# Layer with convolution, neighbourhood and latent attention, gating and PEER experts

A Trainium2 kernel in Tile, and a series of changes to it. Each change is traced through the code, then its result is given.

The kernel holds 256 tokens in two residual tiles `X[0]` and `X[1]` and streams weights through matmul groups, while Python generators (`Gen`) interleave evacuations, transposes and elementwise work with the matmuls. SBUF halves come from `H(i, key)`: for `i >= 8` two neighbouring halves share one 4096-column tile and one slot, so `H(8, "sp")` and `H(9, "sp")` follow `H(8, "sub")` and `H(9, "sub")` under one tag. In the expert stage, `g_gen` writes dense gates to the DRAM tile `b.scratch`, and `r_gen` reads them back for the dense tokens. `sparse` serves the last 64 tokens, `X[1][64:128]`, by gathering rows of `u_rows` and `v_rows` and summing into `Y()`, and `join` puts both parts together. Dependencies tracked per tile order the engines and DMAs, while `drain` and `done` order the generators as the code is traced.

## The inputs

The reference program's inputs, by name, type and shape:

~~~text
x: float32 [1, 256, 2048]
w_in: float32 [1, 2048, 5120]
w_dw: float32 [1, 31, 1024]
b_dw: float32 [1, 1024]
conv_ln_g: float32 [1, 1024]
conv_ln_b: float32 [1, 1024]
rpb: float32 [1, 16, 15, 31]
w_out: float32 [1, 2048, 2048]
w_up: float32 [1, 2048, 8192]
w_down: float32 [1, 8192, 2048]
pre_mix_g: float32 [1, 2048]
post_mix_g: float32 [1, 2048]
pre_mlp_g: float32 [1, 2048]
post_mlp_g: float32 [1, 2048]
positions_2: int32 [1, 256]
g_norm1_2: float32 [1, 2048]
w_in_2: float32 [1, 2048, 9280]
g_q_a_2: float32 [1, 512]
w_uq_2: float32 [1, 512, 16, 192]
g_kv_a_2: float32 [1, 512]
w_ukv_2: float32 [1, 512, 16, 256]
sgu_ln_g_2: float32 [1, 2048]
sgu_ln_b_2: float32 [1, 2048]
w_spatial_2: float32 [1, 8, 128, 128]
b_spatial_2: float32 [1, 8, 128]
b_gate_2: float32 [1, 4096]
w_out_2: float32 [1, 2048, 2048]
g_norm2_2: float32 [1, 2048]
w_peer_q_2: float32 [1, 2048, 8, 256]
peer_keys_2: float32 [1, 8, 2, 128, 128]
peer_u_2: float32 [1, 16384, 2048]
peer_v_2: float32 [1, 16384, 2048]
g_final_2: float32 [2048]
~~~

## The kernel

This version passes the check below. Parts that the changes do not touch are left out, as marked.

~~~python
import numpy as np
import concourse.bass as bass
import concourse.tile as tile
from concourse import mybir
FT = mybir.dt.float32
FR = mybir.dt.float32r
H16 = mybir.dt.float16
I32 = mybir.dt.int32
U32 = mybir.dt.uint32
AF = mybir.ActivationFunctionType
OP = mybir.AluOpType
AX = mybir.AxisListType
D = 2048
T = 256
LOOK = 3
JLOOK = 2
NRAW = 3
NSPL = 4
MASKED = -1e30
GSCALE = 4096.0
class Gen:
    def __init__(self, it, rate=1.0):
        self.it, self.rate, self.count, self.done, self.acc, self.new = it, rate, 0, False, 0.0, True
# ... lines 24 to 31 left out
    def upto(self, n):
        while not self.done and self.count < n:
            self.step()
    def drain(self):
        while not self.done:
            self.step()
def later(it, n=1):
    for _ in range(n):
        yield
    yield from it
class Piece:
    pass
class Builder:
    def __init__(self, nc, tc, d, pool, psum, dump=None, upto=None):
        self.nc, self.tc, self.d, self.dump, self.last_phase = nc, tc, d, dump or {}, upto
        self.ps = [psum.tile([128, 512], FT, name=f"ps{i}") for i in range(8)]
        self.pool, self.halves = pool, {}
        self.raw = [pool.tile([128, 2048], FT, name=f"raw{i}") for i in range(NRAW)]
        self.whi = [pool.tile([128, 1024], FR, name=f"whi{i}") for i in range(NSPL)]
        self.wlo = [pool.tile([128, 1024], FR, name=f"wlo{i}") for i in range(NSPL)]
        self.cst = pool.tile([128, CST_N], FT, name="cst")
        self.vec = pool.tile([128, VEC_N], FT, name="vec")
        self.st = pool.tile([128, 96], FT, name="st")
        self.misc = pool.tile([128, 960], FT, name="misc")
# ... lines 56 to 64 left out
    def H(self, i, key, dt=FT):
        s, n = (i // 2, 4096) if i >= 8 else (10 + i, 2048)
        if self.halves.get(s, (None,))[0] != key:
            self.halves[s] = key, self.pool.tile([128, n], dt, name=f"s{s}_{key}", tag=f"s{s}")
        o = 2048 * (i % 2) if i >= 8 else 0
        return self.halves[s][1][:, o:o + 2048]
    def full(self, i, key, dt=FT):
        self.H(i, key, dt)
        return self.halves[i // 2][1]
# ... lines 74 to 80 left out
    def bank(self):
        b = self.ps[self.spare + self.bk % 4]
        self.bk += 1
        return b
    def dbg(self, name, ap):
        if name in self.dump:
            self.nc.gpsimd.dma_start(self.dump[name], ap)
    def start(self, it, rate=1.0, new=True):
        g = it if isinstance(it, Gen) else Gen(it, rate)
        g.new = new
        self.gens.append(g)
        return g
    def tick(self, weight=1.0):
        for g in list(self.gens):
# ... lines 95 to 101 left out
            if g.done:
                self.gens.remove(g)
    def split(self, hi, lo, src, scale=None, engine=None):
        nc = self.nc
        if scale is None:
# ... lines 107 to 111 left out
    def rsqrt(self, out, ss, n, eps):
        nc = self.nc
        k = out.shape[-1]
        nc.vector.tensor_scalar(out, ss, 1.0 / n, eps, op0=OP.mult, op1=OP.add)
        nc.gpsimd.tensor_tensor(out, out, self.neg_half[:, :k], op=OP.pow)
# ... lines 117 to 177 left out
    def weights(self, p):
        if p.extra is None:
            return self.whi[p.ring % NSPL], self.wlo[p.ring % NSPL]
        t = self.H(p.extra, "head", FR)
        return t[:, 0:1024], t[:, 1024:2048]
# ... lines 183 to 202 left out
    def jit(self, i):
        if i < len(self.pieces) and self.pieces[i].pre:
            self.pieces[i].pre(self.pieces[i])
# ... lines 206 to 271 left out
CST = {"ident": 128, "tri": 128, "tril": 128, "freq": 32, "iota": 128, "one": 4, "neg": 4}
VEC = {"pre_mix_g": 16, "pre_mlp_g": 16, "g_norm1": 16, "g_norm2": 16, "gq": 4, "gkv": 4, "w_dw": 248,
       "b_dw": 8, "ln_g": 8, "ln_b": 8, "b_sp": 8}
CST_N, VEC_N = sum(CST.values()), sum(VEC.values())
def at(table, name):
    o = 0
    for k, n in table.items():
        if k == name:
            return o, n
        o += n
def main(b):
    nc, d = b.nc, b.d
    V, A, G, PE = nc.vector, nc.scalar, nc.gpsimd, nc.tensor
    def C(name):
        o, n = at(CST, name)
        return b.cst[:, o:o + n]
    def W(name):
        o, n = at(VEC, name)
        return b.vec[:, o:o + n]
    ident = C("ident")
    b.neg_half = C("neg")
    H = b.H
    X = [H(h, "x")[:, :] for h in range(2)]
    def v3(ap, n):
        return ap.rearrange("p (c t) -> p c t", c=n)
    def act_pair(key, hi, lo):
        def at(c, n=None):
            out = []
# ... lines 300 to 304 left out
    def lhs_of(pair, order=None):
        return (lambda c: pair(order[c])) if order else pair
# ... lines 307 to 310 left out
    def load_xT(q):
        nc.sync.dma_start(xraw[q // 4][:, q % 4 * 512:q % 4 * 512 + 512], d["xT"][:, q * 512:q * 512 + 512])
# ... lines 313 to 323 left out
    def first_split():
        for q in range(8):
            for c in range(2 * q, 2 * q + 2):
                b.split(*pair1(c), v3(xraw[c // 8][:, :], 8)[:, c % 8], g0[:, c:c + 1])
            yield
# ... lines 329 to 346 left out
    def load_cst():
        nc.sync.dma_start(b.cst, d["cst"])
        gs["norm0"] = b.start(first_norm())
    def load_x(q):
        h, k = divmod(q, 4)
        nc.sync.dma_start(X[h][:, k * 512:k * 512 + 512], d["x"][h * 128:h * 128 + 128, k * 512:k * 512 + 512])
# ... lines 353 to 358 left out
    def uT(j):
        return H(6 + j, "u")[:, :1144].rearrange("p (c t) -> p c t", c=4)
    def acc():
        return v3(H(8, "conv")[:, :], 8)
    def SG(h):
        return H(9, "conv")[:, h * 512:h * 512 + 512]
    def U(h):
        return H(9, "conv")[:, 1024 + h * 512:1536 + h * 512]
    pairy = act_pair("y", (10, 11), (12, 13))
    def QK(i, h):
        return H(9, "conv")[:, i * 1024 + h * 512:i * 1024 + h * 512 + 512]
    def Vt(j, h):
        return H(14, "v")[:, j * 1024 + h * 512:j * 1024 + h * 512 + 512]
    def Pt(i):
        return v3(H(15, "v")[:, i * 512:i * 512 + 512], 2)
    def Pw(i):
        t = H(15, "v")[:, i * 512:i * 512 + 560].rearrange("p (q n) -> p q n", q=2)[:, :, 0:256]
        return t.rearrange("p q (r c) -> p q r c", r=4)[:, :, :, 0:40]
    def Ps(i):
        return v3(H(7, "u")[:, 1152:1472] if i else b.misc[:, 320:640], 2)
    def PTt(i):
        return v3(H(15, "v")[:, 1024 + i * 512:1536 + i * 512], 2)
    def qT(j):
        return v3(H(16 + j, "q")[:, 0:1024], 4)
    def kT(j):
        return v3(H(16 + j, "q")[:, 1024:2048], 4)
    def Bi(i):
        return v3(H(7, "u")[:, 1536:1856] if i else b.misc[:, 0:320], 2)
# ... lines 387 to 395 left out
    def gate_gen(p):
        while not gs["norm0"].done:
            yield
        for h in range(2):
            A.activation(SG(h), b.ps[p.banks[h][0]][:, :], AF.Sigmoid, scale=r0[:, h:h + 1])
        yield
    def post_gate(p):
        gs["gate"] = b.start(gate_gen(p))
    def u_gen(j):
        def evac(c, p):
            A.activation(uT(j)[:, c - 4 * j:c - 4 * j + 2, 15:271], p, AF.Copy)
        yield from transposes(U, 4 * j, evac)
# ... lines 408 to 449 left out
        def colsum(total, out, scale, eps):
            p = b.bank()
            for h in range(2):
                PE.matmul(p[:, h:h + 1], total[:, h * 128:h * 128 + 128], ones[:, 0:1], start=True, stop=True)
            V.tensor_scalar(out, p[:, 0:2], scale, eps, op0=OP.mult, op1=OP.add)
# ... lines 455 to 505 left out
    def qk_evac(dst):
        def f(c, p):
            A.activation(dst()[:, c:c + 2], p, AF.Copy)
        return f
    def q_evac(dst):
        def f(c, p):
            for q in range(2):
                A.activation(dst()[:, c:c + 2, q * 128:q * 128 + 128].rearrange("p c (r w) -> p c r w", r=4),
                             p.rearrange("p c (r q w) -> p c q r w", r=4, q=2)[:, :, q], AF.Copy)
        return f
    def post_q(j):
        def f(p):
            for h in range(2):
                A.activation(QK(0, h), b.ps[p.banks[h][0]][:, :], AF.Copy, scale=r0[:, h:h + 1])
            gs["q", j] = b.start(transposes(lambda h: QK(0, h), 0, q_evac(lambda: qT(j))))
        return f
    def post_k(j):
        def f(p):
            for h in range(2):
                A.activation(QK(1, h), b.ps[p.banks[h][0]][:, :], AF.Copy, scale=r0[:, h:h + 1])
            gs["k", j] = b.start(transposes(lambda h: QK(1, h), 0, qk_evac(lambda: kT(j))))
            gs["na", j] = b.start(na_gen(j), NA_RATE[j])
        return f
    negm = [b.stat(2) for _ in range(2)]
    den = [b.stat(2) for _ in range(2)]
    def bias_load(h, queue=nc.gpsimd):
        queue.dma_start(Bi(h % 2), d["na_bias"][h])
    def bias0():
        for h in range(2):
            bias_load(h, nc.sync)
    def na_gen(j):
        if j == 0:
# ... lines 538 to 545 left out
        for t in range(20):
            m = t // 2
            if t % 2:
                if m >= 3 and m % 2:
                    while ("v", j) not in gs:
                        yield
                    pv = b.bank()
# ... lines 553 to 558 left out
                    b.split(*[t.rearrange("p (r q c) -> p q r c", r=4, q=2) for t in pairy(c)],
                            pv[:, 0:256].rearrange("p (q r c) -> p q r c", q=2, r=4))
                    if m == 9 and j == 1:
                        b.dbg("ya", pairy(8, 8)[0].bitcast(FT))
                        b.dbg("yal", pairy(8, 8)[1].bitcast(FT))
                h = m - 1
                if 0 <= h < 8:
                    for qh in range(2):
                        A.activation(Pw(h % 2)[:, qh], Ps(h % 2)[:, qh].rearrange("p (r c) -> p r c", r=4), AF.Copy,
                                     scale=den[h % 2][:, qh:qh + 1])
                if m < 8:
                    for qh in range(2):
                        P = Ps(m % 2)[:, qh]
# ... lines 572 to 575 left out
            if 0 <= h < 8:
                p = b.bank()
                for kc in range(2):
                    for qh in range(2):
                        PE.transpose(p[:, kc * 256 + qh * 128:kc * 256 + qh * 128 + 128],
                                     Pt(h % 2)[:, qh, kc * 128:kc * 128 + 128], ident)
                A.activation(PTt(h % 2), p[:, :].rearrange("p (k t) -> p k t", k=2), AF.Copy)
            h = m - 1
            if 0 <= h < 8:
# ... lines 585 to 598 left out
    def post_v(j):
        def f(p):
            for h in range(2):
                A.activation(Vt(j, h), b.ps[p.banks[h][0]][:, :], AF.Copy, scale=r0[:, h:h + 1])
            gs["v", j] = True
        return f
# ... lines 605 to 610 left out
    def residual(tag, h, mg, coef, pair, gain, ss, early=0, norm=None):
        def stt(k):
            if mg is not None and k < 4:
                xs = X[h][:, k * 512:k * 512 + 512]
                V.scalar_tensor_tensor(xs, mg(h)[:, k * 512:k * 512 + 512], coef, xs, op0=OP.mult, op1=OP.add)
        def square(k):
            junk = mg(h)[:, k * 512:k * 512 + 512] if mg else b.bank()[:, :]
            A.activation(junk, X[h][:, k * 512:k * 512 + 512], AF.Square, accum_out=ss[:, h, k:k + 1])
# ... lines 619 to 627 left out
        def gen():
            def wait(i):
                for _ in range(WAITS[h][i] if norm else 0):
                    yield "wait"
# ... lines 632 to 639 left out
            for k in range(4):
# ... lines 641 to 645 left out
                if k == early - 1:
                    while (tag, h) not in gs:
                        yield "wait"
                    for _ in range(LAG4):
# ... lines 650 to 658 left out
    def norm_of(out, ss, eps=1e-6):
        V.tensor_reduce(out, ss, axis=AX.X, op=OP.add)
        b.rsqrt(out, out, D, eps)
    def stat2(n):
        return b.stat(2 * n).rearrange("p (h k) -> p h k", h=2)
    def MG(h):
        return H(8 + h, "mg")
    def gb():
        return H(6, "gb")
# ... lines 668 to 672 left out
    def post_sq(MG, gb, ssm, g, then=None):
        def f(p, halves=(0, 1), blocks=(0, 1)):
            for h in halves:
                for k in blocks:
# ... lines 677 to 679 left out
                    A.activation(ps, ps, AF.Square, accum_out=ssm[:, h, 2 * g + k:2 * g + k + 1])
                if then and 1 in blocks:
                    then(h)
        return f
    def bcast(name, n=2048, o=0):
        t = d[name]
        return bass.AP(tensor=t.tensor, offset=t.offset + o, ap=[[0, 128], [1, n]])
# ... lines 687 to 694 left out
    def load_gb():
        nc.gpsimd.dma_start(gb()[:, :], bcast("post_mix_g"))
        return Gen(iter(()))
    for g in range(2):
# ... lines 699 to 705 left out
    def fT(c):
        return v3(H(6 + c // 8, "f")[:, :], 8)[:, c % 8:c % 8 + 2]
    def Rt(i, h):
        return H(17, "r")[:, i * 1024 + h * 512:i * 1024 + h * 512 + 512]
# ... lines 710 to 719 left out
            def evac(c, q):
                A.activation(fT(c), q, AF.Square)
            gs["f", n] = b.start(transposes(lambda h: Rt(n % 2, h), 4 * n, evac))
        return f
    def res_need(name):
        return {4 * q: [(lambda h=h: gs[name, h], q + 1, h) for h in range(2)] for q in range(4)}
# ... lines 726 to 730 left out
    def MG2(h):
        return H(2 + h, "mg2")
    def gb2():
        return H(16, "r")
# ... lines 735 to 742 left out
    pair3 = act_pair("x3", (4, 5), (6, 7))
    def jits(key, parts):
        def at(i):
            i %= 2 * len(parts)
            t = H(parts[i // 2], key, FR)[:, (i % 2) * 1024:(i % 2) * 1024 + 1024]
            return [v3(t[:, 0:512], 2), v3(t[:, 512:1024], 2)]
        return at
    FJ = jits("fj", (14, 15))
    def jit_f(p):
        c = p.c0
        if c == 0:
            nc.gpsimd.dma_start(gb2()[:, :], bcast("post_mlp_g"))
        if c % 2 == 0:
            b.split(*FJ(c // 2), fT(c))
    def lhs2b(c):
        hi, lo = FJ(c // 2)
        return hi[:, c % 2], lo[:, c % 2]
    def then2(h):
        q, c = rr2[:, h:h + 1], c2[:, h:h + 1]
        q4 = rr2[:, 2 + h:3 + h]
        def norm():
            V.tensor_reduce(c, ssm2[:, h:h + 1], axis=AX.X, op=OP.add)
            V.tensor_tensor(c, c, q4, op=OP.mult)
            b.rsqrt(c, c, D, 1e-6)
            V.tensor_tensor(c, c, q, op=OP.mult)
        gs["res2", h] = b.start(residual("x2", h, MG2, c, pair3, W("g_norm1"), ss2, norm=norm), 2.0, False)
        if h == 0:
            gs["res2", h].step()
    for g in range(2):
        w = d["w_down"]
        b.group([w[g, k] for k in range(32)], 1024, 64, lhs2b,
                post_sq(MG2, gb2, ssm2, g, then2 if g else lambda h: h and b.start(gs["ang"])), jit=jit_f,
                chunk_need={60: [lambda: gs["f", 15]]} if g == 0 else None, halves="last" if g else None)
    if b.last_phase == 2:
        return start_loads, first
    b.nst, b.hole = 0, (h0, h1)
    phase3(b, C, W, gs, X, ident, transposes, residual, norm_of, stat2, act_pair, lhs_of, res_need, bcast, jits,
           pair3, ss2, r2)
    return start_loads, first
LAG4 = 4
NORM0 = 5
WAITS = ((1, 0, 1, 3, 1, 2, 0), (0, 2, 0, 1, 0, 1, 2))
SQW = 4
XLOOK = 2
ASIDE = (1, 3, 4, 5, 6, 7)
GATE_RATE = 0.5
SPARSE_RATE = (0.48, 0.30)
CONV_RATE = [1.7, 1.2]
NA_RATE = [1.0, 1.0]
CONV_POOL = (2, 3, 6, 7)
def phase3(b, C, W, gs, X, ident, transposes, residual, norm_of, stat2, act_pair, lhs_of, res_need, bcast, jits,
           pair3, ss2, r2):
    nc, d, H = b.nc, b.d, b.H
    def v3(ap, n):
        return ap.rearrange("p (c t) -> p c t", c=n)
    V, A, G, PE = nc.vector, nc.scalar, nc.gpsimd, nc.tensor
    scale = 192 ** -0.5
    cs = b.misc[:, 768:832].rearrange("p (h f) -> p h f", h=2)
    sn = b.misc[:, 832:896].rearrange("p (h f) -> p h f", h=2)
    tm = b.misc[:, 896:960].rearrange("p (h f) -> p h f", h=2)
    pos_f = b.pos[:, 0:2]
    pos_i = b.pos[:, 2:4].bitcast(I32)
    def angles():
        nc.gpsimd.dma_start(pos_i, d["pos"])
        yield
        yield
        V.tensor_copy(pos_f, pos_i)
        for h in range(2):
# ... lines 811 to 842 left out
    def Cq(h):
        return H(8 + h, "c")
    kd = b.misc[:, 512:768].rearrange("p (h n) -> p h n", h=2)
    def kpe():
        return H(9, "c")[:, 1792:2048]
    def pairc(c):
        return [v3(H(i, "ct", FR)[:, :], 8)[:, c] for i in (10, 11)]
    ssc = stat2(2)
    rc = b.stat(4).rearrange("p (h k) -> p h k", h=2)
    def post_c(c0, w, n):
        def f(p):
            for h in range(2):
                A.activation(Cq(h)[:, c0:c0 + w], b.ps[p.banks[h][0]][:, :w], AF.Copy, scale=r2[:, h:h + 1])
            if n == 2:
                gs["c"] = b.start(c_gen())
        return f
    def c_gen():
# ... lines 860 to 867 left out
            def evac(c, p):
                for i in range(2):
                    b.split(*pairc(c + i), p[:, i], gain[:, c + i - 4 * k:c + i - 4 * k + 1])
# ... lines 871 to 882 left out
        for h in range(2):
            PE.transpose(p[:, h * 128:h * 128 + 128], kd[:, h], ident)
        A.activation(kpe(), p[:, :256], AF.Copy)
        yield
    def VS(h):
        return H(2 + h, "vs")
# ... lines 889 to 892 left out
    def wT():
        return v3(H(9, "c")[:, 0:1024], 8)
    def post_v(j):
        def f(p):
# ... lines 897 to 903 left out
            if j == 1:
                gs["c"].drain()
                nc.gpsimd.dma_start(H(9, "c")[:, 0:1024], d["w_sp"])
                for i, name in enumerate(("sgu_g", "sgu_b")):
                    nc.gpsimd.dma_start(gr(i), bcast(name))
            if j == 3:
                gs["ln"] = b.start(ln_gen(), 1.4)
        return f
    def gr(i):
        return H(14 + i, "g")[:, :]
    def OA(h):
        return H(12 + h, "oa")
    def ln_gen():
# ... lines 917 to 928 left out
        for j in range(5):
# ... lines 930 to 939 left out
            if j > 0:
                while ("su", j - 1) not in gs:
                    yield
                s0 = (j - 1) * 512
# ... lines 944 to 956 left out
    def post_u(j):
        def f(p):
            for h in range(2):
                A.activation(OA(h)[:, j * 512:j * 512 + 512], b.ps[p.banks[h][0]][:, :], AF.Gelu_apprx_tanh,
                             scale=r2[:, h:h + 1])
            gs["su", j] = True
        return f
    def tq(h):
        return H(17, "vv")[:, h * 512:h * 512 + 512]
    def tk(h):
        return H(17, "vv")[:, 1024 + h * 512:1536 + h * 512]
    def qn(g):
        return v3(H(14 + g % 2, "qn")[:, 0:1024], 4)
    def kn(g):
        return v3(H(14 + g % 2, "qn")[:, 1024:2048], 4)
    def vv(g, h):
        return H(16, "vv")[:, (g % 2) * 1024 + h * 512:(g % 2) * 1024 + h * 512 + 512]
    def qp():
        return v3(H(8, "c")[:, :], 8)
    Pm = [b.misc[:, i * 384:i * 384 + 384].rearrange("p (k t) -> p k t", k=3) for i in range(2)]
    def PT(i):
        return H(9, "c")[:, 1024 + i * 384:1024 + i * 384 + 384]
# ... lines 979 to 981 left out
    def evac_to(dst):
        def f(c, p):
            A.activation(dst()[:, c:c + 2], p, AF.Copy)
        return f
    def pe_buf(j):
        return (lambda h: vv(1, h), lambda h: vv(0, h)) if j else (tq, tk)
# ... lines 988 to 994 left out
    def post_pe(j):
        def f(p):
            gs["c"].drain()
            for h in range(2):
                A.activation(pe_buf(j)[0](h), b.ps[p.banks[h][0]][:, :], AF.Copy, scale=rc[:, h, 0:1])
            gs["pe", j] = b.start(pe_gen(j))
        return f
    def post_qn(g):
        def f(p):
            gs["pe", 0].drain()
            for h in range(2):
                A.activation(tq(h), b.ps[p.banks[h][0]][:, :], AF.Copy, scale=rc[:, h, 0:1])
            gs["qn", g] = b.start(transposes(tq, 0, evac_to(lambda: qn(g))))
        return f
    def post_kn(g):
        def f(p):
            for h in range(2):
                A.activation(tk(h), b.ps[p.banks[h][0]][:, :], AF.Copy, scale=rc[:, h, 1:2])
            gs["kn", g] = b.start(transposes(tk, 0, evac_to(lambda: kn(g))))
        return f
    def post_vv(g):
        def f(p):
# ... lines 1017 to 1019 left out
            for h in range(2):
                A.activation(vv(g, h), b.ps[p.banks[h][0]][:, :], AF.Copy, scale=rc[:, h, 1:2])
            gs["mla", g] = b.start(mla_gen(g))
        return f
    def mla_gen(g):
# ... lines 1025 to 1029 left out
        for t in range(11):
            if t % 2:
                i = (t - 1) // 2
                if i < 4:
                    P = Pm[i % 2]
# ... lines 1035 to 1039 left out
            if 0 <= i:
# ... lines 1041 to 1046 left out
                for h in range(2):
                    A.activation(OA(h)[:, (4 * g + i) * 128:(4 * g + i) * 128 + 128], p[:, h * 128:h * 128 + 128],
                                 AF.Copy, scale=den[i][:, h:h + 1])
            i += 1
            if 0 <= i < 4:
                V.reciprocal(den[i], den[i])
                p = b.bank()
                for c in range(3):
                    PE.transpose(p[:, c * 128:c * 128 + 128], Pm[i % 2][:, c], ident)
                A.activation(PT(i % 2), p[:, :384], AF.Copy)
            i += 1
            if i < 4:
# ... lines 1059 to 1066 left out
                P = Pm[i % 2]
                S = p[:, :384].rearrange("p (k t) -> p k t", k=3)
# ... lines 1069 to 1076 left out
    def uq(n, post):
        b.group([d["w_uq"][n]], 512, 4, lq, post, need=[lambda: gs["c"]])
    def ukv(n, post):
        b.group([d["w_ukv"][n]], 512, 4, lambda c: lq(c + 4), post, need=[lambda: gs["c"]])
    def in2(n, post, **kw):
        b.group([d["w_in2"][n, k] for k in range(4)], 512, 16, pair3, post, **kw)
    GATES = [(0, 1), (1, 1), (2, 1), (0, 0), (3, 1), (1, 0), (2, 0), (3, 0)]
    def bg(i):
        return H(9, "c")[:, (i % 2) * 512:(i % 2) * 512 + 512]
    pairm = act_pair("mg", (10, 14), (11, 15))
    def load_bg(i):
        j, second = GATES[i]
        nc.gpsimd.dma_start(bg(i), bcast("b_gate", 512, 512 * j + 2048 * second))
    def post_gate(i):
        j, second = GATES[i]
        def f(p):
            if not second:
                gs["mla", j].drain()
                if j >= 2:
# ... lines 1096 to 1103 left out
            for h in range(2):
                A.activation(t[h], t[h], AF.Tanh, scale=0.5)
                o = (VS if second else OA)(h)[:, s]
                V.scalar_tensor_tensor(o, t[h], 1.0, o, op0=OP.add, op1=OP.mult)
                if not second:
                    V.tensor_tensor(o, o, VS(h)[:, s], op=OP.add)
            if not second:
                def evac(c, p):
                    b.split(*pairm(c, 2), p, 0.5)
                gs["mg", j] = b.start(later(transposes(OA, 4 * j, evac, col=512 * j)))
        return f
    def gate(i):
        j, second = GATES[i]
        in2(8 + 2 * j + 1 - second, post_gate(i), need=[first_bg] if i == 0 else ())
    def first_bg():
        gs["ln"].drain()
        load_bg(0)
        load_bg(1)
        return Gen(iter(()))
# ... lines 1123 to 1153 left out
        def half(c, h):
            return [v3(H(2 + 2 * h + k, "h", FR)[:, :], 16)[:, c] for k in range(2)]
    def both(c):
        return pairh.half(c, 1)[0]
    def fuse():
        for c in range(0, 16, 4):
            yield
            yield
            t = [v3(H(4 + k, "h", FR)[:, :], 16)[:, c:c + 4] for k in range(2)]
            A.activation(t[0][:, :, 64:128], t[1][:, :, 0:64], AF.Copy)
    def lhs_pq(c, h):
        hi, lo = pairh.half(c, h)
        return hi, hi, lo
    def lhs_u(c, h):
        if h:
            return both(c), both(c)[:, 0:64]
        return lhs_pq(c, 0)
    def post_o(g):
        def f(p, halves=(0, 1), blocks=(0, 1)):
            for h in halves:
                for k in blocks:
                    s = slice((2 * g + k) * 512, (2 * g + k) * 512 + 512)
                    V.tensor_tensor(X[h][:, s], X[h][:, s], b.ps[p.banks[h][k]][:, :], op=OP.add)
                if 1 not in blocks:
                    continue
                if g:
# ... lines 1180 to 1189 left out
    def Qp(n, h):
        return H(6, "top")[:, (n % 2) * 1024 + h * 512:(n % 2) * 1024 + h * 512 + 512]
    def qT(n):
        return v3(H(7, "g")[:, (n % 2) * 1024:(n % 2) * 1024 + 1024], 4)
    def keys():
        return v3(H(16, "k")[:, :], 16)
    def SUB(h):
        return H(8 + h, "sub")
    def key_gen(n):
        if n:
            gs["key", n - 1].drain()
        for _ in transposes(lambda h: Qp(n, h), 0, evac_to(lambda: qT(n))):
            yield
        yield
        for h in range(2):
            p = b.bank()
            for i in range(4):
                PE.matmul(p[:, i * 128:i * 128 + 128], qT(n)[:, i, h * 128:h * 128 + 128], keys()[:, 4 * n + i],
                          start=True, stop=True)
            A.activation(SUB(h)[:, n * 512:n * 512 + 512], p[:, :], AF.Copy)
            yield
        if n == 3:
# ... lines 1212 to 1215 left out
    FOLD = fold[:, 64:128]
    def post_pq(n):
        def f(p):
            if n == 0:
                for h in range(2):
                    gs["res3", h].drain()
                norm_of(r3, ss3)
                nc.gpsimd.dma_start(H(16, "k")[:, :], d["keysT"])
                for r, lo in ((rd, 0), (rsp, 64)):
                    for o in (0, 64):
                        nc.gpsimd.dma_start(r[o:o + 64, :], r3[lo:lo + 64, 1:2])
                nc.gpsimd.dma_start(fold, d["fold"])
            for h in range(2):
                A.activation(Qp(n, h), b.ps[p.banks[h][0]][:, :], AF.Copy, scale=r3[:, h:h + 1])
            gs["key", n] = b.start(key_gen(n))
            gs["lists", n] = b.start(lists_gen(n))
            if n == 2:
                gs["fuse"] = b.start(fuse())
            if n == 3:
                gs["top"] = b.start(top_gen(), 1.0)
        return f
    for n in range(4):
        b.group([d["w_pq"][n, k] for k in range(4)], 512, 16, lhs_pq, post_pq(n), byhalf=True,
                chunk_need=res_need("res3") if n == 0 else None, halves="first" if n == 0 else None,
                extra=(8, 9, 12, 13) if n == 0 else ())
    iota = C("iota")
    def sarr16():
        t = H(7, "g")[:, 1024:2048].bitcast(H16)
        return (t[:, 0:256], t[:, 256:512], t[:, 512:1024].rearrange("p (q t) -> p q t", q=2),
                t[:, 1024:1280].rearrange("p (n t) -> p n t", t=2))
    def top16(vals, idx, src, tmp):
        V.max(vals[:, 0:8], src)
        V.max_index(idx[:, 0:8], vals[:, 0:8], src)
        V.match_replace(tmp, vals[:, 0:8], src, -3.0e38)
        V.max(vals[:, 8:16], tmp)
        V.max_index(idx[:, 8:16], vals[:, 8:16], tmp)
    def found():
        t = H(12, "top")
        return t[:, 0:512], t[:, 512:1024].bitcast(U32), t[:, 1024:1536], [t[:, 1536 + i * 256:1792 + i * 256] for i in range(2)]
    def lists_gen(n):
        V16, I16, _, rep = found()
        while not (gs["key", n].done and (n == 0 or gs["lists", n - 1].done)):
            yield
        for h in range(2):
            for m in range(4 * n, 4 * n + 4):
                o = (h * 16 + m) * 16
                top16(V16[:, o:o + 16], I16[:, o:o + 16], SUB(h)[:, m * 128:m * 128 + 128], rep[m % 2][:, :128])
                yield
    def top_gen():
        V16, I16, If, rep = found()
        while not gs["lists", 3].done:
            yield
        V.tensor_copy(If, I16)
        yield
        t8 = H(8, "sub")
        T16 = t8[:, 0:128]
        Pi, Pa, Pb = (t8[:, k * 128:k * 128 + 128].bitcast(U32) for k in (1, 2, 3))
        Fa, Fb, E = t8[:, 512:640], t8[:, 640:768], t8[:, 768:1152]
        sm = t8[:, 1152:1160]
        cand, eq = H(16, "k")[:, :], H(17, "k")[:, :]
        i1, i2, g12, it2 = sarr16()
        V.tensor_copy(it2, iota[:, :, None].to_broadcast([128, 128, 2]))
        for h in range(2):
            v4 = V16[:, h * 256:h * 256 + 256].rearrange("p (m q k) -> p m q k", m=8, q=2)
            f4 = If[:, h * 256:h * 256 + 256].rearrange("p (m q k) -> p m q k", m=8, q=2)
            for m in (0, 4):
                V.tensor_tensor(cand[:, m * 256:m * 256 + 1024].rearrange("p (m a c) -> p m a c", m=4, a=16),
                                v4[:, m:m + 4, 0, :, None].to_broadcast([128, 4, 16, 16]),
                                v4[:, m:m + 4, 1, None, :].to_broadcast([128, 4, 16, 16]), op=OP.add)
                yield
            for m in range(8):
                top16(T16[:, m * 16:m * 16 + 16], Pi[:, m * 16:m * 16 + 16], cand[:, m * 256:m * 256 + 256],
                      rep[m % 2])
# ... lines 1289 to 1313 left out
            if h:
# ... lines 1315 to 1317 left out
                V.tensor_copy(share[64:128], E[64:128, 256:320])
                nc.gpsimd.dma_start(which[0:64], t[64:128, 64:128])
                nc.gpsimd.dma_start(share[0:64], E[64:128, 320:384])
            for _ in range(4):
                yield
            p = b.bank()
            for k in range(3):
                PE.transpose(p[:, k * 128:k * 128 + 128], E[:, k * 128:k * 128 + 128], ident)
            s = slice(h * 128, h * 128 + 128)
            V.tensor_copy(i1[:, s], p[:, 0:128])
            V.tensor_copy(i2[:, s], p[:, 128:256])
            V.tensor_scalar(g12[:, 0, s], p[:, 256:384], GSCALE, None, op0=OP.mult)
            V.scalar_tensor_tensor(g12[:, 1, s], p[:, 256:384], GSCALE, g12[:, 0, s], op0=OP.mult, op1=OP.subtract)
            yield
        gs["G"] = b.start(g_gen(), GATE_RATE)
    which, share, act = b.vec[:, 192:256].bitcast(I32), b.vec[:, 256:320], b.misc[:, 896:960]
    def Y():
        return H(9, "sp")[:, :]
    def sparse():
        xs = H(8, "sp")[:, :]
        buf = [H(5, "gb")[:, :], H(16, "k")[:, :], H(17, "k")[:, :]]
        hi, lo = slice(64, 128), slice(0, 64)
        V.tensor_tensor(xs[hi], X[1][hi], Y()[hi], op=OP.mult)
        nc.sync.dma_start(xs[lo], xs[hi])
        def load(g):
            at = bass.IndirectOffsetOnAxis(ap=which[:, g % 64:g % 64 + 1], axis=0)
            nc.gpsimd.indirect_dma_start(buf[g % 3], None, d["v_rows" if g // 64 else "u_rows"], at)
        def gelu(a, z):
            A.activation(act[:, a:z], act[:, a:z], AF.Gelu_apprx_tanh, scale=rsp)
            V.tensor_tensor(act[:, a:z], act[:, a:z], share[:, a:z], op=OP.mult)
        for g in range(3):
            load(g)
        yield
        A.activation(Y()[hi], X[1][hi], AF.Copy)
        G.memset(Y()[lo], 0.0)
        G.memset(X[1][hi], 0.0)
        yield
        for g in range(128):
            t, a = buf[g % 3], act[:, g % 64:g % 64 + 1]
            if g < 64:
                V.tensor_tensor_reduce(t, t, xs, 1.0, 0.0, OP.mult, OP.add, a)
            else:
                V.scalar_tensor_tensor(Y(), t, a, Y(), op0=OP.mult, op1=OP.add)
            if g + 3 < 128:
                load(g + 3)
            if g in (32, 64):
                gelu(g - 32, g)
            yield
    def ring(e, h):
        j = e % 4
        return v3(H(14 + j // 2, "rc")[:, j % 2 * 1024:j % 2 * 1024 + 1024] if h else H(10 + j, "ra")[:, :], 16)
    def GT(h):
        return H(7, "g")[:, h * 512:h * 512 + 512]
    def turn(n):
        c = 4 * (n % 4)
        if n == 8:
            gs["top"].drain()
        for h in range(2):
# ... lines 1376 to 1379 left out
                if h:
                    PE.matmul(p[:, k * w:k * w + w], g, FOLD, start=True, stop=True)
                else:
                    PE.transpose(p[:, k * w:k * w + w], g, ident)
            A.activation(ring(n // 4, h)[:, c:c + 4], v3(p[:, :4 * w], 4), AF.Gelu_apprx_tanh)
            yield
    def post_U(n):
        def f(p):
            if n and ("s", n - 1) in gs:
                gs["s", n - 1].drain()
            for h in range(2):
                A.activation(GT(h), b.ps[p.banks[h][0]][:, :], AF.Copy, scale=rd if h else r3[:, 0:1])
            gs["s", n] = b.start(turn(n))
            if n % 4 == 3:
                gs["R", n // 4] = b.start(r_gen(n // 4))
        return f
    def pairs(ap, n):
        return ap.rearrange("p (u n t) -> p u n t", u=4, t=2)
    def g_gen():
        i1, i2, g12, it2 = sarr16()
        i1, i2, g1, g2 = (a.rearrange("p (k u t) -> p k u t", u=4, t=2) for a in (i1, i2, g12[:, 0], g12[:, 1]))
        nc.gpsimd.dma_start(Y(), bcast("g_n2"))
        numbers = it2[:, None, :, :].to_broadcast([128, 4, 128, 2])
        room = [H(5, "gb"), H(17, "k")]
        out = [H(16, "k")[:, i * 1024:i * 1024 + 1024] for i in range(2)]
        def tables(k):
            return [pairs(room[k % 2][:, q * 512:q * 512 + 512].bitcast(H16), 128) for q in range(3)]
        for k in range(25):
            if k < 24:
                oh, go, eq = tables(k)
                i1k, i2k, g1k, g2k = (a[:, k, :, None, :].to_broadcast([128, 4, 128, 2]) for a in (i1, i2, g1, g2))
                V.tensor_tensor(oh, numbers, i2k, op=OP.is_equal)
                V.tensor_tensor(eq, numbers, i1k, op=OP.is_equal)
                V.tensor_tensor(go, eq, g1k, op=OP.mult)
                V.tensor_tensor(eq, eq, g2k, op=OP.mult)
                yield
            if k:
                k -= 1
                oh, *gates = tables(k)
                to = out[k % 2].rearrange("p (n t) -> p t n", t=8)
                for j in range(2):
                    p = b.bank()
                    for i in range(4 * j, 4 * j + 4):
                        for q in range(2):
                            PE.matmul(p[:, i % 4 * 128:i % 4 * 128 + 128], oh[:, i // 2, :, i % 2],
                                      gates[q][:, i // 2, :, i % 2], start=q == 0, stop=q == 1)
                    A.activation(to[:, 4 * j:4 * j + 4], v3(p[:, :], 4), AF.Copy, scale=1.0 / GSCALE)
                nc.gpsimd.dma_start(b.scratch[k], out[k % 2])
        gs["sp"] = b.start(sparse(), SPARSE_RATE[0])
    def r_gen(e):
        while not (gs["s", 4 * e + 3].done and "G" in gs and gs["G"].done and (e == 0 or gs["R", e - 1].done)):
            yield
        t = H(7, "g")[:, 1024:2048]
        for j in range(3):
            nc.sync.dma_start(t.rearrange("p (k m) -> p k m", k=8),
                              b.scratch[8 * j:8 * j + 8, :, 128 * e:128 * e + 128].rearrange("k p m -> p k m"))
            yield
            yield
            yield
            R = ring(e, j // 2)[:, :, j % 2 * 64:j % 2 * 64 + 64].rearrange("p n (k t) -> p k n t", k=8)
            V.tensor_tensor(R, R, t.rearrange("p (k n t) -> p k n t", k=8, n=16), op=OP.mult)
            yield
    def VJ(i):
        t = H(6, "vj", FR)[:, i % 2 * 768:i % 2 * 768 + 768]
        return v3(t[:, 0:256], 2), v3(t[:, 256:512], 2), t[:, 512:768].rearrange("p (c k t) -> p c k t", c=2, k=2)
    def jit_V(es):
        def f(p):
            if p.c0 % 2 == 0:
                e = es[p.c0 // 16]
                gs["s", 4 * e + 3].drain()
                gs["top"].drain()
                gs["G"].drain()
                gs["R", e].drain()
                hi, lo, two = VJ(p.c0 // 2)
                c = p.c0 % 16
                b.split(hi, lo, ring(e, 0)[:, c:c + 2])
                b.split(two[:, :, 0], two[:, :, 1], ring(e, 1)[:, c:c + 2])
        return f
    def lhsV(c, h):
        hi, lo, two = VJ(c // 2)
        if h:
            return two[:, c % 2].rearrange("p k t -> p (k t)"), two[:, c % 2, 0]
        return hi[:, c % 2], hi[:, c % 2], lo[:, c % 2]
    ssf = stat2(4)
    rf = b.stat(2)
    def gf():
        return H(2, "gf")
    def post_V(last, g):
        def f(p, halves=(0, 1), blocks=(0, 1)):
            if last and g == 0:
                nc.gpsimd.dma_start(gf()[:, :], bcast("g_final"))
                gs["gain"] = b.start(gain_gen(), 0.25)
            for h in halves:
                for k in blocks:
                    s = slice((2 * g + k) * 512, (2 * g + k) * 512 + 512)
                    V.tensor_tensor(X[h][:, s], X[h][:, s], b.ps[p.banks[h][k]][:, :], op=OP.add)
                    if last and h == 0:
                        A.activation(b.bank()[:, :], X[h][:, s], AF.Square,
                                     accum_out=ssf[:, h, 2 * g + k:2 * g + k + 1])
                    elif last and g:
                        gs["sp"].drain()
                        gs["gain"].drain()
                        join(2 * g + k)
            if last and g and 1 in blocks:
                for h in halves:
                    r = rf[:, h:h + 1]
                    norm_of(r, ssf[:, h:h + 1])
                    parts = [slice(0, 1024), slice(1024, 1536), slice(1536, 2048)]
                    xs = [X[h][:, s] for s in parts]
                    V.tensor_tensor(xs[1], xs[1], gf()[:, parts[1]], op=OP.mult)
                    A.activation(xs[0], xs[0], AF.Copy, scale=r)
                    V.tensor_scalar(xs[1], xs[1], r, None, op0=OP.mult)
                    V.scalar_tensor_tensor(xs[2], xs[2], r, gf()[:, parts[2]], op0=OP.mult, op1=OP.mult)
                    for k in (1, 0, 2):
                        (nc.scalar if k == 0 else nc.sync).dma_start(d["out"][h * 128:h * 128 + 128, parts[k]], xs[k])
        return f
    def join(k):
        s = slice(k * 512, k * 512 + 512)
        p = b.bank()
        PE.matmul(p[:, :], fold[:, 64:192], X[1][:, s], start=True, stop=False)
        PE.matmul(p[:, :], fold[:, 0:128], Y()[:, s], start=False, stop=True)
        A.activation(X[1][:, s], p[:, :], AF.Copy)
        A.activation(p[:, :], p[:, :], AF.Square, accum_out=ssf[:, 1, k:k + 1])
    def gain_gen():
        for h in range(2):
            yield
            if h:
                while not gs["sp"].done:
                    yield
                for k in range(2):
# ... lines 1510 to 1512 left out
    def pace(i):
        if "sp" in gs:
            gs["sp"].rate = SPARSE_RATE[i]
        return Gen(iter(()))
    def U_pass(e):
        for n in range(4 * e, 4 * e + 4):
            b.group([d["peer_u"][n, k] for k in range(4)], 512, 16, lhs_u, post_U(n), byhalf=True,
                    need=[lambda: gs["fuse"]] if n == 0 else [lambda: pace(0)] if n % 4 == 0 else ())
    def V_pass(es):
        for g in range(2):
            b.group([d["peer_v"][e, g, k] for e in es for k in range(8)], 1024, 16 * len(es), lhsV,
                    post_V(es[-1] == 7, g), jit=jit_V(es), halves="last" if g and es[-1] == 7 else None,
                    byhalf=True, turns=(1, 0), need=() if g else [lambda: pace(1)])
    for e in range(4):
# ... lines 1527 to 1531 left out
def build(nc, tc, d, dump=None, upto=None):
    with tc.tile_pool(name="sb", bufs=1) as pool, \
            tc.tile_pool(name="ps", bufs=1, space=bass.MemoryType.PSUM) as psum, \
            tc.tile_pool(name="dr", bufs=1, space=bass.MemoryType.DRAM) as dram, tc.manual_schedule():
        b = Builder(nc, tc, d, pool, psum, dump, upto)
        b.scratch = dram.tile([24, 128, 1024], FT, name="scratch")
# ... lines 1538 to 1540 left out
        for j in range(2):
            nc.gpsimd.memset(b.H(6 + j, "u")[:, :1144], 0.0)
        b.run()
def tiles(w, width, kc):
    k, n = w.shape
    w = w.reshape(k // 128 // kc, kc, 128, n // width, width)
    return np.ascontiguousarray(w.transpose(3, 0, 2, 1, 4)).reshape(n // width, k // 128 // kc, 128, kc * width)
def cols(v):
    return np.asarray(v).reshape(-1, 128).T
# ... lines 1550 to 1566 left out
def prepare(i):
# ... lines 1568 to 1605 left out
    o["fold"] = np.concatenate([0 * e, e, 0 * e], 1)
    o["g_n2"] = i["g_norm2_2"][0]
    o["u_rows"], o["v_rows"] = (i[k][0].reshape(16384, D) for k in ("peer_u_2", "peer_v_2"))
    u = i["peer_u_2"][0].reshape(32, 512, 4, 4, 128)
# ... lines 1610 to 1613 left out
def kernel(**inputs):
# ... lines 1615 to 1618 left out
    d = {k: nc.dram_tensor(f"in_{k}", a.shape, mybir.dt.from_np(a.dtype), kind="ExternalInput").ap()
         for k, a in arrays.items()}
    d["out"] = nc.dram_tensor("out", (T, D), FT, kind="ExternalOutput").ap()
# ... lines 1622 to 1626 left out
~~~

## The check

Each version is built for the chip and then run in the instruction-level simulator with its race detector on. The run must end, and the outputs must be finite and agree with the reference within bounds. A version can fail by a data race (a PSUM bank conflict among them), a semaphore race, a deadlock, NaN or inf, wrong values, a read of memory that it has not written, or a refusal by the build. The simulator fills memory that was never written with NaN and refuses most reads of bytes that still belong to an earlier tile. Tile gives a tile its slot at its first write; tiles of one tag take their slots in the order in which the code first writes them, while other ready work may be reordered; a deadlock over slots is found when the kernel is built.

## Change 1, to the kernel above

~~~diff
--- before.py
+++ after.py
@@ -1431,9 +1431,8 @@
             yield
         t = H(7, "g")[:, 1024:2048]
         for j in range(3):
-            nc.sync.dma_start(t.rearrange("p (k m) -> p k m", k=8),
-                              b.scratch[8 * j:8 * j + 8, :, 128 * e:128 * e + 128].rearrange("k p m -> p k m"))
-            yield
+            nc.gpsimd.dma_start(t.rearrange("p (k m) -> p k m", k=8),
+                                b.scratch[8 * j:8 * j + 8, :, 128 * e:128 * e + 128].rearrange("k p m -> p k m"))
             yield
             yield
             R = ring(e, j // 2)[:, :, j % 2 * 64:j % 2 * 64 + 64].rearrange("p n (k t) -> p k n t", k=8)
~~~

The change issues the three loads per `e` from `b.scratch` in `r_gen` on the GpSimd queue instead of the Sync queue, and drops one of the three yields after each. Two things are to be checked: whether each multiply into `R` reads `t` only after its load has landed, and whether each load reads `b.scratch` only after the stores of `g_gen` have landed.

`t` is `H(7, "g")[:, 1024:2048]`; each load writes it and the `V.tensor_tensor(R, R, ...)` of the same round reads it. Both name one tile, so the multiply waits for the load's completion whichever queue issues it, and load j + 1 waits for multiply j. The yields only decide what other generators trace in between. The `sarr16` tables lie in the same columns, but `r_gen` goes on only once `gs["G"].done`, so their readers in `g_gen` come earlier.

`g_gen` stores slabs k = 0 to 23 with `nc.gpsimd.dma_start(b.scratch[k], out[k % 2])`, and load j reads slabs 8j to 8j + 7. Stores and loads now share a queue, which the Trainium skill, page "DMA: Bandwidth & Descriptors", says does not order a read behind an earlier write; a completion semaphore does. `b.scratch` is a tracked DRAM tile and all 24 stores are traced before `gs["G"].done`, so each load carries that wait. The waits point only at earlier work, so the queue cannot block itself, and `jit_V` still drains `gs["R", e]` before it reads the ring.

Verdict: it passes the check.

Result: the version passed the check.

## Change 2, on top of change 1

~~~diff
--- before.py
+++ after.py
@@ -786,7 +786,7 @@
 XLOOK = 2
 ASIDE = (1, 3, 4, 5, 6, 7)
 GATE_RATE = 0.5
-SPARSE_RATE = (0.48, 0.30)
+SPARSE_RATE = (0.45, 0.28)
 CONV_RATE = [1.7, 1.2]
 NA_RATE = [1.0, 1.0]
 CONV_POOL = (2, 3, 6, 7)
@@ -1254,7 +1254,7 @@
         return t[:, 0:512], t[:, 512:1024].bitcast(U32), t[:, 1024:1536], [t[:, 1536 + i * 256:1792 + i * 256] for i in range(2)]
     def lists_gen(n):
         V16, I16, _, rep = found()
-        while not (gs["key", n].done and (n == 0 or gs["lists", n - 1].done)):
+        while not gs["key", n].done:
             yield
         for h in range(2):
             for m in range(4 * n, 4 * n + 4):
@@ -1263,8 +1263,9 @@
                 yield
     def top_gen():
         V16, I16, If, rep = found()
-        while not gs["lists", 3].done:
-            yield
+        for n in range(4):
+            gs["key", n].drain()
+            gs["lists", n].drain()
         V.tensor_copy(If, I16)
         yield
         t8 = H(8, "sub")
@@ -1337,8 +1338,13 @@
         xs = H(8, "sp")[:, :]
         buf = [H(5, "gb")[:, :], H(16, "k")[:, :], H(17, "k")[:, :]]
         hi, lo = slice(64, 128), slice(0, 64)
-        V.tensor_tensor(xs[hi], X[1][hi], Y()[hi], op=OP.mult)
-        nc.sync.dma_start(xs[lo], xs[hi])
+        nc.gpsimd.dma_start(buf[2], bcast("g_n2"))
+        A.activation(Y()[hi], X[1][hi], AF.Copy)
+        G.memset(Y()[lo], 0.0)
+        V.tensor_tensor(xs[hi], X[1][hi], buf[2][hi], op=OP.mult)
+        nc.gpsimd.dma_start(xs[lo], xs[hi])
+        G.memset(X[1][hi], 0.0)
+        yield
         def load(g):
             at = bass.IndirectOffsetOnAxis(ap=which[:, g % 64:g % 64 + 1], axis=0)
             nc.gpsimd.indirect_dma_start(buf[g % 3], None, d["v_rows" if g // 64 else "u_rows"], at)
@@ -1398,7 +1404,6 @@
     def g_gen():
         i1, i2, g12, it2 = sarr16()
         i1, i2, g1, g2 = (a.rearrange("p (k u t) -> p k u t", u=4, t=2) for a in (i1, i2, g12[:, 0], g12[:, 1]))
-        nc.gpsimd.dma_start(Y(), bcast("g_n2"))
         numbers = it2[:, None, :, :].to_broadcast([128, 4, 128, 2])
         room = [H(5, "gb"), H(17, "k")]
         out = [H(16, "k")[:, i * 1024:i * 1024 + 1024] for i in range(2)]
@@ -1476,7 +1481,6 @@
                         A.activation(b.bank()[:, :], X[h][:, s], AF.Square,
                                      accum_out=ssf[:, h, 2 * g + k:2 * g + k + 1])
                     elif last and g:
-                        gs["sp"].drain()
                         gs["gain"].drain()
                         join(2 * g + k)
             if last and g and 1 in blocks:
~~~

The change lowers `SPARSE_RATE`, relaxes the wait in `lists_gen`, drains in `top_gen`, loads `g_n2` into `buf[2]` in a new opening block of `sparse`, and drops a drain of `gs["sp"]`. Two things are to be checked: whether `gs["gain"].drain()` can end given the wait in `gain_gen`, and whether `Y()[hi]` holds the residual from `X[1][hi]` when the `v_rows` sums begin.

`gain_gen` at h = 1 loops on `while not gs["sp"].done:`, and `drain` steps only the generator it is called on. A return of `gs["gain"].drain()` therefore means that all 128 trips of `sparse` are traced before `join`. An unfinished `sparse` there would keep the build looping, but no half-made sum can reach `join`. The values are settled at the other place.

The new opening block runs `A.activation(Y()[hi], X[1][hi], AF.Copy)`, forms `xs[hi]`, and ends with `G.memset(X[1][hi], 0.0)`. Tile tracking keeps the memset behind both readers, so at that moment `Y()[hi]` is right.

The old block still stands after the three calls of `load(g)`. It runs the same `A.activation` a second time, and its source now holds zeros, or dense sums added by `post_V` in between, never the residual. `Y()[hi]` is overwritten with that before the trips g >= 64 add the `v_rows` rows. In `join`, output partitions 64 to 127 come from `Y()` alone, through `fold[:, 0:128]`, so tokens 192 to 255 finish without their residual.

Verdict: it gives wrong values.

Result: the version gave wrong values.

~~~text
output 0 (1, 256, 2048): relative error 5.462e-01 (under 2e-2 is asked for); farthest at (0, 248, 175): -2.2190675735473633 for 3.065068483352661
~~~

## Change 3, to the kernel above

~~~diff
--- before.py
+++ after.py
@@ -1398,7 +1398,6 @@
     def g_gen():
         i1, i2, g12, it2 = sarr16()
         i1, i2, g1, g2 = (a.rearrange("p (k u t) -> p k u t", u=4, t=2) for a in (i1, i2, g12[:, 0], g12[:, 1]))
-        nc.gpsimd.dma_start(Y(), bcast("g_n2"))
         numbers = it2[:, None, :, :].to_broadcast([128, 4, 128, 2])
         room = [H(5, "gb"), H(17, "k")]
         out = [H(16, "k")[:, i * 1024:i * 1024 + 1024] for i in range(2)]
~~~

The change removes from `g_gen` the broadcast load of `g_n2` into `Y()`. Two things are to be checked: whether `Y()[hi]` has been written with the gain when `sparse` multiplies it by `X[1][hi]` into `xs[hi]`, and whether the "sp" tile behind `H(8, "sp")` and `H(9, "sp")` gets its slot only after the last read of the "sub" tile.

`sparse` opens with `V.tensor_tensor(xs[hi], X[1][hi], Y()[hi], op=OP.mult)`. `xs` is `H(8, "sp")`, columns 0 to 2047 of a 4096-column tile, and `Y()` is `H(9, "sp")`, columns 2048 to 4095 of the same tile. The removed load was the write that put the gain into those columns. The first writes of `Y()` in `sparse`, the `A.activation` copy and `G.memset(Y()[lo], 0.0)`, stand after the first `yield`, behind the multiply.

On the slot: `top_gen` makes its last transposes of `E`, part of the "sub" tile, before `gs["G"] = b.start(g_gen(), GATE_RATE)`, and `g_gen` starts `sparse` as its last act. The "sp" tile's first write, now `xs[hi]`, is traced after those reads and waits for "sub" to be released. The slot order holds.

A slot does not supply contents. The multiply reads `Y()[hi]`, bytes last written as `SUB(1)`, where `key_gen` put 4 x 512 scores. They still belong to the "sub" tile, so the read through "sp" is refused. A chip would multiply the residual by key scores in place of the gain.

Verdict: it reads memory that it has not written, or goes out of bounds.

Result: the version read memory that it had not written, or went out of bounds.

~~~text
RuntimeError: Attempt to read data for sbuf tensor s4_sp_14096 (id: 83) accessed memory that's potentially conflicting with
  - s4_sub_11108 (line 68, 
~~~

## Change 4, on top of change 1

~~~diff
--- before.py
+++ after.py
@@ -786,7 +786,7 @@
 XLOOK = 2
 ASIDE = (1, 3, 4, 5, 6, 7)
 GATE_RATE = 0.5
-SPARSE_RATE = (0.48, 0.30)
+SPARSE_RATE = (0.45, 0.28)
 CONV_RATE = [1.7, 1.2]
 NA_RATE = [1.0, 1.0]
 CONV_POOL = (2, 3, 6, 7)
@@ -1398,7 +1398,6 @@
     def g_gen():
         i1, i2, g12, it2 = sarr16()
         i1, i2, g1, g2 = (a.rearrange("p (k u t) -> p k u t", u=4, t=2) for a in (i1, i2, g12[:, 0], g12[:, 1]))
-        nc.gpsimd.dma_start(Y(), bcast("g_n2"))
         numbers = it2[:, None, :, :].to_broadcast([128, 4, 128, 2])
         room = [H(5, "gb"), H(17, "k")]
         out = [H(16, "k")[:, i * 1024:i * 1024 + 1024] for i in range(2)]
~~~

The change lowers both values of `SPARSE_RATE` and removes from `g_gen` the broadcast load of `g_n2` into `Y()`. Two things are to be checked: whether `sparse` has finished its sums into `Y()` at the new rates before `join` reads them, and whether `Y()[hi]` holds the gain when `sparse` forms `xs[hi]` from it.

`post_V` calls `gs["sp"].drain()`, then `gs["gain"].drain()`, then `join(2 * g + k)`. `drain` repeats `while not self.done: self.step()`, with no use of the rate, so all 128 trips of `sparse` are traced before `join` at 0.45 and 0.28 as at any other values. The `PE.matmul` on `Y()[:, s]` then waits for the last sum through the tile. The wait on `gs["sp"].done` in `gain_gen` is met as well. The rates harm nothing.

The gain came into `Y()` by the one DMA that the diff deletes from `g_gen`. `sparse` begins with `V.tensor_tensor(xs[hi], X[1][hi], Y()[hi], op=OP.mult)`, and its own copy and memset into `Y()` come only after the loads and a `yield`. `xs` and `Y()` are the two halves of one "sp" tile, so this instruction makes the tile's first write in one half while it reads the other half unwritten.

That half last held `SUB(1)`, the scores that `key_gen` wrote to the "sub" tile under the same tag. The bytes still belong to "sub", and the simulator refuses the read at this multiply. On a chip the scores would stand in for the gain.

Verdict: it reads memory that it has not written, or goes out of bounds.

Result: the version read memory that it had not written, or went out of bounds.

~~~text
RuntimeError: Attempt to read data for sbuf tensor s4_sp_14097 (id: 83) accessed memory that's potentially conflicting with
  - s4_sub_11108 (line 68, 
~~~

## Change 5, to the kernel above

~~~diff
--- before.py
+++ after.py
@@ -1263,8 +1263,9 @@
                 yield
     def top_gen():
         V16, I16, If, rep = found()
-        while not gs["lists", 3].done:
-            yield
+        for n in range(4):
+            gs["key", n].drain()
+            gs["lists", n].drain()
         V.tensor_copy(If, I16)
         yield
         t8 = H(8, "sub")
@@ -1337,8 +1338,13 @@
         xs = H(8, "sp")[:, :]
         buf = [H(5, "gb")[:, :], H(16, "k")[:, :], H(17, "k")[:, :]]
         hi, lo = slice(64, 128), slice(0, 64)
-        V.tensor_tensor(xs[hi], X[1][hi], Y()[hi], op=OP.mult)
-        nc.sync.dma_start(xs[lo], xs[hi])
+        nc.gpsimd.dma_start(buf[2], bcast("g_n2"))
+        A.activation(Y()[hi], X[1][hi], AF.Copy)
+        G.memset(Y()[lo], 0.0)
+        V.tensor_tensor(xs[hi], X[1][hi], buf[2][hi], op=OP.mult)
+        nc.gpsimd.dma_start(xs[lo], xs[hi])
+        G.memset(X[1][hi], 0.0)
+        yield
         def load(g):
             at = bass.IndirectOffsetOnAxis(ap=which[:, g % 64:g % 64 + 1], axis=0)
             nc.gpsimd.indirect_dma_start(buf[g % 3], None, d["v_rows" if g // 64 else "u_rows"], at)
~~~

The change makes `top_gen` drain the `key` and `lists` generators, and gives `sparse` an opening block that loads `g_n2` into `buf[2]`, copies `X[1][hi]`, forms `xs` and issues memsets. Two things are to be checked: whether `Y()[hi]` holds the residual from `X[1][hi]` when the `v_rows` sums begin, and whether every drain in `top_gen` can end given the wait in `lists_gen`.

Three writes now reach `Y()[hi]` before any `v_rows` row. `g_gen` loads `g_n2` there. The opening block copies `X[1][hi]` into it and, after forming `xs[hi]` from `buf[2][hi]`, runs `G.memset(X[1][hi], 0.0)`. Then the retained block, past the three `load(g)` calls and a `yield`, runs `A.activation(Y()[hi], X[1][hi], AF.Copy)` once more.

By that third write the source is zero, or holds dense sums that `post_V` added in between; the residual is gone from it. The copy replaces the good contents of `Y()[hi]`, and the trips g >= 64 accumulate on that. `join` builds output partitions 64 to 127 from `Y()` alone, since the last 64 columns of `fold[:, 64:192]` are `0*e`. Tokens 192 to 255 therefore end without their residual, in finite and properly ordered data.

The drains do end. `top_gen` takes n = 0 to 3 in order and drains `key` n before `lists` n. When `lists_gen(n)` tests its condition inside its drain, `gs["key", n].done` holds and, for n > 0, `gs["lists", n - 1]` was drained one round earlier. The failure lies wholly in the repeated copy.

Verdict: it gives wrong values.

Result: the version gave wrong values.

~~~text
output 0 (1, 256, 2048): relative error 5.462e-01 (under 2e-2 is asked for); farthest at (0, 248, 175): -2.219076156616211 for 3.065063953399658
~~~
